# A change to a kernel

A Trainium2 kernel in Tile for eight cores. Each change is traced through the code before it is run; then its result is given, and at the end why.

## The inputs

From the reference program:

~~~python
D_MODEL = 1024
BATCH = 1
SEQ = 2048
DEPTH = 1
CTX_LEN = 256
GRID_W = 64
HG_HEADS = 8
HG_HEAD_DIM = 128
HG_WIDTH = HG_HEADS * HG_HEAD_DIM
CONV_GROUPS = 8
CONV_WIDTH = 1024
CONV_K = 3
MIX_WIDTH = HG_WIDTH + CONV_WIDTH
HG_COLS = 5 * HG_WIDTH
CONV_COLS = 4 * CONV_WIDTH
IN_COLS = HG_COLS + CONV_COLS
CHUNK = 64
EPS = 1e-6
kernel_name = 'hymba_hgrn2_shortconv_prefix_dit'
_drawn_inputs = setup_float32
def setup_float32(seed: int = 0) -> dict:
    key = jax.random.key(0)
    ks = jax.random.split(key, 13)
    f32 = jnp.float32
    x = jax.random.normal(ks[0], (BATCH, SEQ, D_MODEL), f32)
    c = jax.random.normal(ks[1], (BATCH, D_MODEL), f32)
    ctx = jax.random.normal(ks[2], (BATCH, CTX_LEN, D_MODEL), f32)
    c_ctx = jax.random.normal(ks[3], (D_MODEL,), f32)
    norm_w = 1.0 + 0.02 * jax.random.normal(ks[4], (DEPTH, D_MODEL), f32)
    w_ada = 0.5 * D_MODEL ** -0.5 * jax.random.normal(ks[5], (DEPTH, D_MODEL, 3 * D_MODEL), f32)
    b_ada = 0.02 * jax.random.normal(ks[6], (DEPTH, 3 * D_MODEL), f32)
    w_in = D_MODEL ** -0.5 * jax.random.normal(ks[7], (DEPTH, D_MODEL, IN_COLS), f32)
    hg_lb_logits = 0.1 * jax.random.normal(ks[8], (2, DEPTH + 1, HG_WIDTH), f32)
    hg_onorm_w = 1.0 + 0.02 * jax.random.normal(ks[9], (DEPTH, HG_HEAD_DIM), f32)
    conv_w = CONV_K ** -0.5 * jax.random.normal(ks[10], (DEPTH, CONV_K, CONV_WIDTH), f32)
    w_out = MIX_WIDTH ** -0.5 * jax.random.normal(ks[11], (DEPTH, MIX_WIDTH, D_MODEL), f32)
    final_norm_w = 1.0 + 0.02 * jax.random.normal(ks[12], (D_MODEL,), f32)
    return {'x': x, 'c': c, 'ctx': ctx, 'c_ctx': c_ctx, 'norm_w': norm_w, 'w_ada': w_ada,
            'b_ada': b_ada, 'w_in': w_in, 'hg_lb_logits': hg_lb_logits, 'hg_onorm_w': hg_onorm_w,
            'conv_w': conv_w, 'w_out': w_out, 'final_norm_w': final_norm_w}
def setup_float32(seed=0):
    import zlib
    import numpy as np
    out = dict(_drawn_inputs(seed))
    spreads = {}
    factors = {'ctx': 64.0,
     'c_ctx': 64.0,
     'norm_w': 6.53,
     'b_ada': 2.905,
     'hg_lb_logits': 33.684,
     'hg_onorm_w': 64.0,
     'final_norm_w': 8.357}
    for name, (base, spread) in spreads.items():
        noise = np.random.default_rng([zlib.crc32(name.encode()), seed]).standard_normal(out[name].shape)
        drawn = base * np.exp(spread * noise) if base else spread * noise
        out[name] = __import__('jax').numpy.asarray(drawn.astype(out[name].dtype))
    for name, factor in factors.items():
        out[name] = (out[name] * factor).astype(out[name].dtype)
    return out
def setup_inputs():
    return {k: jnp.asarray(v).astype(jnp.bfloat16) for k, v in setup_float32(0).items()}
~~~

## The kernel

This version passes the check below.

~~~python
from concourse import mybir
import concourse.bass as bass
from concourse.masks import make_identity
from concourse.libnrt import (
    PhysicalAddress,
    get_dma_mask_from_physical,
    logical_to_physical_core_id,
)
BF = mybir.dt.bfloat16
F32 = mybir.dt.float32
I32 = mybir.dt.int32
U16 = mybir.dt.uint16
A = mybir.AluOpType
AF = mybir.ActivationFunctionType
EPS = 1e-6
MESH = ("core_a", "core_b", "hbm")
GROUPS = [list(range(8))]
def input_shard_spec():
    return {
        "w_ada": (None, None, MESH),
        "b_ada": (None, MESH),
        "hg_lb_logits": (None, None, MESH),
        "conv_w": (None, None, MESH),
    }
def kernel(tc, ins, outs):
    nc = tc.nc
    out = outs[0]
    V, G, S, PE, SY = nc.vector, nc.gpsimd, nc.scalar, nc.tensor, nc.sync
    pid = SY.partition_id()
    with (
        tc.sbuf_pool(name="cst", bufs=1) as cst,
        tc.sbuf_pool(name="wk", bufs=1) as wk,
        tc.psum_pool(name="psum", bufs=2) as pp,
    ):
        def bank(tag, name, dt=F32, n=512):
            return pp.tile([128, n], dt, name=name, tag=tag)
        S.preload_act_table_set("silu_and_others")
        crow = cst.tile([19, 128], BF, name="crow")
        rows = cst.tile([16, 128], BF, name="rows")
        xo = [cst.tile([128, 1024], BF, name=f"xo{h}") for h in range(2)]
        xc = cst.tile([32, 1024], BF, name="xc", tag="xc")
        def load_x(h):
            for gg in range(2):
                SY.dma_start(out=xo[h][64 * gg:64 * gg + 64, :],
                             in_=ins["x"][0, bass.ds(pid * 64 + 512 * (2 * h + gg), 64), :])
        wada = cst.tile([128, 8, 384], BF, name="wada", tag="ycv0")
        wav = ins["w_ada"][0].rearrange("(k p) c -> p k c", p=128)
        S.dma_start(out=wada[:, 0:4], in_=wav[:, 0:4])
        load_x(0)
        SY.dma_start(out=wada[:, 4:8], in_=wav[:, 4:8])
        load_x(1)
        S.dma_start(out=crow[0:8, :], in_=ins["c"][0].rearrange("(k p) -> k p", p=128))
        S.dma_start(out=crow[8:16, :], in_=ins["c_ctx"][:].rearrange("(k p) -> k p", p=128))
        S.dma_start(out=crow[16:19, :], in_=ins["b_ada"][0].rearrange("(k p) -> k p", p=128))
        G.dma_start(out=rows[0:8, :], in_=ins["norm_w"][0].rearrange("(k p) -> k p", p=128))
        G.dma_start(out=rows[8:12, :], in_=ins["hg_lb_logits"][:, :, :].rearrange("a b p -> (a b) p"))
        G.dma_start(out=rows[12:15, :], in_=ins["conv_w"][0])
        G.dma_start(out=rows[15:16, :], in_=ins["hg_onorm_w"][:, :])
        W = [cst.tile([128, 8, 128], BF, name=f"W{j}", tag=f"W{j}") for j in range(9)]
        wv = ins["w_in"][0].rearrange("(k p) (j c) -> p j k c", p=128, j=9)
        wo = [None] + [cst.tile([128, 4, 1024], BF, name=f"wo{q_}") for q_ in range(1, 4)]
        wos = cst.tile([128, 4, 4, 128], BF, name="wos", tag="ycv0")
        woc = ins["w_out"][0].rearrange("(q k p) c -> p q k c", p=128, k=4)
        def load_w(j, after=None, k0=0):
            if after is not None:
                V.tensor_copy(out=W[j][0:1, k0, 0:1], in_=after)
            return SY.dma_start(out=W[j][:, k0:], in_=wv[:, j, k0:, bass.ds(pid * 128, 128)])
        load_w(2)
        SY.dma_start(out=xc[:], in_=ins["ctx"][0, bass.ds(pid * 32, 32), :])
        SY.dma_start(out=W[3][:, 0:4], in_=wv[:, 3, 0:4, bass.ds(pid * 128, 128)])
        ident = cst.tile([128, 128], BF, name="ident")
        make_identity(nc, ident[:])
        ones = cst.tile([128, 128], BF, name="ones")
        V.memset(ones[:], 1.0)
        mhalf = cst.tile([128, 4], F32, name="mhalf")
        V.memset(mhalf[:], -0.5)
        ip = cst.tile([128, 32], I32, name="ip")
        it = cst.tile([128, 32], I32, name="it")
        G.iota(ip[:], pattern=[[0, 32]], base=0, channel_multiplier=1)
        G.iota(it[:], pattern=[[1, 32]], base=0, channel_multiplier=0)
        startup = tc.manual_schedule(engines={mybir.EngineType.PE, mybir.EngineType.Activation,
                                              mybir.EngineType.DVE, mybir.EngineType.Pool})
        startup.__enter__()
        warm = bank("lv", "warm")
        def keep_warm(n, rhs):
            for _ in range(n):
                PE.matmul(warm[:, 0:rhs.shape[-1]], lhsT=ones[:], rhs=rhs, start=True, stop=True)
        ssq = cst.tile([128, 3, 2], F32, name="ssq")
        rr = cst.tile([128, 3], F32, name="rr")
        junk = cst.tile([128, 1024], BF, name="junk", tag="X0")
        hs = [cst.tile([128, 8, 2, 64], BF, name=f"hs{h}", tag=f"hs{h}") for h in range(2)] + [cst.tile([128, 8, 32], BF, name="hs2")]
        hT = [cst.tile([128, 8, 512 if g < 4 else 256], BF, name=f"hT{g}", tag=f"hT{g}") for g in range(5)]
        ada = cst.tile([128, 8, 6], F32, name="ada")
        cols = cst.tile([128, 35], F32, name="cols")
        ada1 = cst.tile([128, 3, 2], F32, name="ada1")
        sc = cst.tile([128, 2, 8], BF, name="sc")
        xs = xo + [xc]
        def sumsq(h):
            n, x = (128, xo[h]) if h < 2 else (32, xc)
            w = 512 if h == 0 else 1024
            S.activation(out=junk[0:n, 0:w], in_=x[:, 0:w], func=AF.Square, scale=1.0 / 32, accum_out=ssq[0:n, h, 0:1])
            if h:
                return
            V.scalar_tensor_tensor(out=junk[0:n, 512:1024], in0=x[:, 512:1024], scalar=1.0 / 1024, in1=x[:, 512:1024],
                                   op0=A.mult, op1=A.mult, accum_out=ssq[0:n, h, 1:2])
        def rsq(h):
            n = 128 if h < 2 else 32
            sl = slice(h, h + 1)
            G.tensor_scalar(out=rr[0:n, sl], in0=ssq[0:n, h, 0:1], scalar1=ssq[0:n, h, 1:2] if h == 0 else 0.0,
                            scalar2=EPS, op0=A.add, op1=A.add)
            G.tensor_tensor(out=rr[0:n, sl], in0=rr[0:n, sl], in1=mhalf[0:n, 0:1], op=A.pow)
        def spread(h):
            n = 128 if h < 2 else 32
            dg = dgs[h] = wk.tile([128, 128], BF, name="dg", tag="dg", bufs=2)
            V.tensor_scalar(out=dg[0:n, 0:n], in0=ident[0:n, 0:n], scalar1=rr[0:n, h:h + 1], scalar2=None, op0=A.mult)
        dgs = {}
        def normalise(h):
            n = 128 if h < 2 else 32
            dg = dgs[h]
            for b in range(2):
                pt = bank("pj" if h == 0 else "cj" if h == 1 else "tp", f"pt{h}b{b}")
                for k in range(4):
                    PE.matmul(pt[:, k * n:(k + 1) * n], lhsT=xs[h][:, (4 * b + k) * 128:(4 * b + k + 1) * 128],
                              rhs=dg[0:n, 0:n], start=True, stop=True)
                o = hs[h][:, 4 * b:4 * b + 4]
                if h < 2:
                    o = o.rearrange("p k g t -> p (k g t)")
                else:
                    o = o.rearrange("p k t -> p (k t)")
                if b == 0 and h != 1:
                    V.tensor_copy(out=o, in_=pt[:, 0:4 * n])
                else:
                    S.activation(out=o, in_=pt[:, 0:4 * n], func=AF.Copy)
        def share(g):
            src = hs[g // 2][:, :, g % 2, :] if g < 4 else hs[2][:]
            if g < 2:
                return [cc.remote_dma_broadcast_einops(hT[g][:, 4 * i:4 * i + 4], src[:, 4 * i:4 * i + 4],
                                                       remote_sem=cc.sems[(g, 9 + g)[i]], repeat="R p k t -> S p k (R t)")
                        for i in range(2)]
            return cc.remote_dma_broadcast_einops(hT[g][:], src, remote_sem=cc.sems[g], repeat="R p k t -> S p k (R t)")
        def arrive(g, inc):
            if g < 2:
                for i in range(2):
                    cc.wait_inc(cc.sems[(g, 9 + g)[i]], inc[i], acquire=[hT[g][:, 4 * i:4 * i + 4]])
            else:
                cc.wait_inc(cc.sems[g], inc, acquire=[hT[g][:]])
        def modulate(g):
            v = 0 if g < 4 else 1
            for k in range(8):
                x = hT[g][:, k]
                if g == 0 and k > 6:
                    S.activation(out=x, in_=x, func=AF.Identity, scale=gs[:, v, k:k + 1], bias=sh[:, v, k:k + 1])
                else:
                    (G if g == 4 else V).tensor_scalar(out=x, in0=x, scalar1=gs[:, v, k:k + 1], scalar2=sh[:, v, k:k + 1],
                                    op0=A.mult, op1=A.add)
        acc = tc.collective(replica_groups=GROUPS, shared_outs=[ada[:]] + [t[:] for t in hT + wo[1:]], sems=11)
        cc = acc.__enter__()
        pc0 = bank("tp", "pc0", BF, 1024)
        PE.transpose(pc0[:, 0:19], crow[:, :], ident[0:19, 0:19])
        S.activation(out=sc[:].rearrange("p a k -> p (a k)"), in_=pc0[:, 0:16], func=AF.Silu)
        sumsq(0)
        V.tensor_copy(out=cols[:, 32:35], in_=pc0[:, 16:19])
        rsq(0)
        spread(0)
        normalise(0)
        pada = bank("tp", "pada")
        for b in range(3):
            for k in range(8):
                PE.matmul(pada[:, 2 * b:2 * b + 2], lhsT=wada[:, k, b * 128:(b + 1) * 128],
                          rhs=sc[:, :, k], start=(k == 0), stop=(k == 7))
        V.tensor_tensor(out=ada1[:], in0=pada[:, 0:6].rearrange("p (b v) -> p b v", b=3),
                        in1=cols[:, 32:35].unsqueeze(2).broadcast_to([128, 3, 2]), op=A.add)
        sumsq(1)
        inc = cc.remote_dma_broadcast_einops(
            ada[:], ada1[:].rearrange("p b v -> p (b v)"), remote_sem=cc.sems[5], repeat="R p f -> S p R f")
        i0 = share(0)
        load_w(3, hs[0][0:1, 7, 0, 0:1], 4)
        keep_warm(4, xo[0][:, 0:512])
        pcol = bank("lv", "pcol", BF, 1024)
        PE.transpose(pcol[:, 0:16], rows[:, :], ident[0:16, 0:16])
        V.tensor_copy(out=cols[:, 16:32], in_=pcol[:, 0:16])
        rsq(1)
        spread(1)
        cc.wait_inc(cc.sems[5], inc, acquire=[ada[:]])
        adav = ada[:].rearrange("p r (b v) -> p v (r b)", v=2)
        gs = cst.tile([128, 2, 8], F32, name="gs")
        sh = cst.tile([128, 2, 8], F32, name="sh")
        for v in range(2):
            V.scalar_tensor_tensor(out=gs[:, v, :], in0=adav[:, v, 8:16], scalar=1.0,
                                   in1=cols[:, 16:24], op0=A.add, op1=A.mult)
            V.tensor_copy(out=sh[:, v, :], in_=adav[:, v, 0:8])
        normalise(1)
        i1, i2 = share(1), share(2)
        keep_warm(1, xo[1][:, 0:512])
        arrive(0, i0)
        modulate(0)
        load_w(0, hs[1][0:1, 7, 0, 0:1])
        fa = cst.tile([128, 2], F32, name="fa")
        fb = cst.tile([128, 2], F32, name="fb")
        dl = cst.tile([128, 2], F32, name="dl")
        lg = cols[:, 24:28].rearrange("p (a b) -> p a b", b=2)
        V.tensor_tensor(out=dl[:], in0=lg[:, :, 0], in1=lg[:, :, 1], op=A.subtract)
        S.activation(out=dl[:], in_=dl[:], func=AF.Tanh, scale=0.5)
        V.tensor_scalar(out=fb[:], in0=dl[:], scalar1=-0.25, scalar2=0.25, op0=A.mult, op1=A.add)
        V.tensor_scalar(out=fa[:], in0=dl[:], scalar1=0.25, scalar2=0.75, op0=A.mult, op1=A.add)
        i3 = share(3)
        load_w(1, hT[0][0:1, 0, 0:1])
        arrive(1, i1)
        modulate(1)
        V.tensor_scalar(out=ip[:], in0=ip[:], scalar1=31, scalar2=None, op0=A.bitwise_and)
        V.tensor_tensor(out=ip[:], in0=ip[:], in1=it[:], op=A.bitwise_xor)
        masks = cst.tile([128, 5, 32], U16, name="masks")
        for l in range(5):
            V.tensor_scalar(out=masks[:, l, :], in0=ip[:], scalar1=float(1 << l), scalar2=None, op0=A.is_ge)
        startup.__exit__(None, None, None)
        for j in (4, 7, 5, 8, 6):
            wl = load_w(j, hT[1][0:1, 0, 0:1])
        V.tensor_copy(out=wos[0:1, 0, 0, 0:1], in_=hT[1][0:1, 0, 0:1])
        for q_ in range(4):
            SY.dma_start(out=wos[:, q_], in_=woc[:, q_, :, bass.ds(pid * 128, 128)])
        fnw = {n: cst.tile([128, 1024 // n], BF, name=f"fnw{n}") for n in (2, 4)}
        with tc.issue_after(wl.ins):
            for n in (2, 4):
                for c in range(n):
                    SY.dma_start(out=fnw[n][128 // n * c:128 // n * (c + 1), :],
                                 in_=ins["final_norm_w"][1024 // n * c:1024 // n * (c + 1)].unsqueeze(0).broadcast_to([128 // n, 1024 // n]))
        gcol = cst.tile([128, 1], F32, name="gcol")
        SY.dma_start(out=gcol[:], in_=ada[:].rearrange("p r f -> p (r f)")[:, bass.ds(pid * 2 + 32, 1)])
        NCH = (8, 8, 2)
        th, T, T16, K, Q, q, VT = [], [], [], [], [], [], []
        KA = cst.tile([128, 2, 2, 128, 8], BF, name="KA", tag="KA")
        QA = cst.tile([128, 2, 2, 128, 8], BF, name="QA", tag="QA")
        for h in range(3):
            n = NCH[h]
            T.append([cst.tile([128, 2, 128 >> l, n], F32, name=f"T{h}{l}", tag=f"T{n}_{l}", bufs=2 if l == 7 else 1) for l in range(8)])
            th.append([T[h][0][:, d] for d in range(2)])
            T16.append([cst.tile([128, 2, 128 >> l, n], BF, name=f"Tb{h}{l}", tag=f"Tb{n}_{l}") for l in range(7)])
            K.append(KA[:, h] if h < 2 else cst.tile([128, 2, 128, n], BF, name="K2"))
            VT.append(cst.tile([128, n, 128], BF, name=f"VT{h}"))
            if h < 2:
                Q.append(QA[:, h])
                q.append(cst.tile([128, 128, n], BF, name=f"q{h}", tag="q", bufs=2))
        def place(g):
            return (g // 2, 4 * (g % 2), 4) if g < 4 else (2, 0, 2)
        pend, ready, turn = [], [], [0]
        def block(name, steps, evac):
            turn[0] ^= 1
            tag = ("pj", "cj")[turn[0]]
            while sum(t == tag for t, _, _ in pend) > 1:
                flush(1)
            ps = bank(tag, name)
            for u in steps(ps):
                u()
                yield
            pend.append((tag, name, lambda: evac(ps)))
        def flush(n=None):
            for _ in range(len(pend) if n is None else n):
                _, name, ev = pend.pop(0)
                ev()
                ready.append(name)
        def cols_of(j, g):
            n = 512 if g < 4 else 256
            def steps(ps):
                return [lambda k=k: PE.matmul(ps[:, 0:n], lhsT=W[j][:, k, :], rhs=hT[g][:, k, :],
                                              start=(k == 0), stop=(k == 7)) for k in range(8)]
            return steps
        def zblock(g, d):
            h, c0, n = place(g)
            def evac(ps):
                f = th[h][d][:, :, c0:c0 + n]
                S.activation(out=f.rearrange("p t c -> p c t"),
                             in_=ps[:, 0:128 * n].rearrange("p (c t) -> p c t", t=128), func=AF.Tanh, scale=0.5)
                S.activation(out=f, in_=f, func=AF.Identity, scale=fb[:, d:d + 1], bias=fa[:, d:d + 1])
            return block(f"z{g}{d}", cols_of(2 + d, g), evac)
        def qblock(g):
            h, c0, n = place(g)
            def evac(ps):
                S.activation(out=q[h][:, :, c0:c0 + n].rearrange("p t c -> p c t"),
                             in_=ps[:].rearrange("p (c t) -> p c t", t=128), func=AF.Copy)
            return block(f"q{g}", cols_of(0, g), evac)
        def vblock(g):
            h, c0, n = place(g)
            def steps(ps):
                def unit(i, k0):
                    for k in range(k0, k0 + 4):
                        PE.matmul(ps[:, i * 128:(i + 1) * 128], lhsT=hT[g][:, k, 128 * i:128 * i + 128],
                                  rhs=W[1][:, k, :], start=(k == 0), stop=(k == 7))
                return [lambda i=i, k0=k0: unit(i, k0) for i in range(n) for k0 in (0, 4)]
            def evac(ps):
                S.activation(out=VT[h][:, c0:c0 + n, :].rearrange("p c v -> p (c v)"), in_=ps[:, 0:128 * n], func=AF.Copy)
            return block(f"v{g}", steps, evac)
        def kprep(h):
            for d in range(2):
                V.tensor_scalar(out=K[h][:, d], in0=th[h][d], scalar1=-1.0, scalar2=1.0, op0=A.mult, op1=A.add)
        def tree(h, eng=None):
            for l in range(7):
                src = T[h][l][:].rearrange("p d (b e) c -> p (d b) e c", e=2)
                G.tensor_tensor(out=T[h][l + 1][:].rearrange("p d b c -> p (d b) c"),
                                in0=src[:, :, 0, :], in1=src[:, :, 1, :], op=A.mult)
                if eng is not None and l < 6:
                    eng.tensor_copy(out=T16[h][l + 1][:], in_=T[h][l + 1][:])
        def cast(h, l):
            if l > 6:
                return
            S.activation(out=T16[h][l][:], in_=T[h][l][:], func=AF.Copy)
        def scale_blocks(h, l, arr, d, e):
            n, c = NCH[h], 1 << l
            x = arr[:, :, :, :].rearrange("p m (b e i) c -> p m b e i c", e=2, i=c)
            t = T16[h][l][:].rearrange("p d (b e) c -> p d b e c", e=2)
            dT, dA = d
            nb = 64 >> l
            a = x[:, dA, :, e]
            return V.tensor_tensor(out=a, in0=a,
                            in1=t[:, dT, :, 1 - e, :].unsqueeze(2).broadcast_to([128, nb, c, n]), op=A.mult)
        def update_k(h, l):
            scale_blocks(h, l, K[h], (0, 0), 0)
            scale_blocks(h, l, K[h], (1, 1), 1)
        def update_q(h, l):
            scale_blocks(h, l, Q[h], (0, 1), 1)
            scale_blocks(h, l, Q[h], (1, 0), 0)
        def interleaved(arr, l, j, ch):
            c = 1 << l
            full = arr[:]
            pstride = full.ap[0][0]
            off = full.offset + (32 * j) * 8 + ch
            return bass.AP(full.tensor, off, [[pstride, 128], [2 * c * 8, 16 // c], [128 * 8 + c * 8, 2], [8, c]])
        def merged(arr, l):
            c = 1 << l
            full = arr[:]
            x = cst.tile([128, 128, 8], BF, name="X", tag=f"X{l % 2}")
            S.activation(
                out=x[:].rearrange("p (b e i) c -> p b e (i c)", e=2, i=c), func=AF.Copy,
                in_=bass.AP(full.tensor, full.offset,
                            [[full.ap[0][0], 128], [2 * c * 8, 64 // c], [128 * 8 + c * 8, 2], [1, 8 * c]]))
            return x
        At = []
        def intra(h, nfs):
            At.append(cst.tile([128, 8, 128], BF, name=f"At{h}"))
            at = At[h]
            D = wk.tile([128, 8, 32], BF, name="D", tag="D", bufs=2)
            kd = cst.tile([128, 128, 8], BF, name="kd", tag="xc")
            V.tensor_tensor(out=kd[:], in0=K[h][:, 0], in1=K[h][:, 1], op=A.add)
            flush()
            if h:
                fill(8)
            ps = bank("lv", f"lvd{h}")
            for ch in range(8):
                for j in range(4):
                    b = slice(32 * j, 32 * j + 32)
                    PE.matmul(ps[b, 32 * ch:32 * ch + 32], lhsT=kd[:, b, ch], rhs=q[h][:, b, ch],
                              start=True, stop=True, tile_position=(0, 32 * j))
            x = merged(K[h], 0)
            if h == 0:
                cast(h, 1)
            S.activation(out=D[:].rearrange("p c t -> p (c t)"), in_=ps[:, 0:256], func=AF.Copy)
            V.tensor_tensor(out=Q[h][:, 1], in0=q[h][:], in1=T16[h][0][:, 0], op=A.mult)
            V.tensor_tensor(out=Q[h][:, 0], in0=q[h][:], in1=T16[h][0][:, 1], op=A.mult)
            for l in range(5):
                nf = nfs[l]
                update_k(h, l)
                flush()
                if h == 0:
                    cast(h, l + 2)
                xn = merged(K[h], l + 1) if l < 4 else None
                fill(nf)
                ps = bank("lv", f"lv{l}h{h}")
                for ch in range(8):
                    for j in range(4):
                        PE.matmul(ps[32 * j:32 * j + 32, 32 * ch:32 * ch + 32], lhsT=x[:, 32 * j:32 * j + 32, ch],
                                  rhs=interleaved(Q[h], l, j, ch), start=True, stop=True, tile_position=(0, 32 * j))
                V.copy_predicated(out=D[:], mask=masks[:, l, :].unsqueeze(1).broadcast_to([128, 8, 32]),
                                  data=ps[:, 0:256].rearrange("p (c t) -> p c t", t=32))
                update_q(h, l)
                x = xn
                yield l
            for j in range(4):
                b = slice(32 * j, 32 * j + 32)
                V.tensor_copy(out=at[b, :, b], in_=D[b, :, :])
            flush()
            fill(nfs[5])
            ps = bank("lv", f"lv5h{h}")
            for ch in range(8):
                for j in range(4):
                    b = slice(32 * j, 32 * j + 32)
                    o = slice(32 * (j ^ 1), 32 * (j ^ 1) + 32)
                    PE.matmul(ps[b, 32 * ch:32 * ch + 32], lhsT=K[h][:, j & 1, b, ch], rhs=Q[h][:, (j & 1) ^ 1, o, ch],
                              start=True, stop=True, tile_position=(0, 32 * j))
            for j in range(4):
                b = slice(32 * j, 32 * j + 32)
                o = slice(32 * (j ^ 1), 32 * (j ^ 1) + 32)
                S.activation(out=at[b, :, o], in_=ps[b, 0:256].rearrange("p (c t) -> p c t", t=32), func=AF.Copy)
            update_k(h, 5)
            update_q(h, 5)
            yield 5
            flush()
            fill(nfs[6])
            ps = bank("lv", f"lv6h{h}")
            for ch in range(8):
                for j in range(4):
                    b = slice(32 * j, 32 * j + 32)
                    e = j // 2
                    o = slice(64 * (1 - e), 64 * (1 - e) + 64)
                    PE.matmul(ps[b, 64 * ch:64 * ch + 64], lhsT=K[h][:, e, b, ch], rhs=Q[h][:, 1 - e, o, ch],
                              start=True, stop=True, tile_position=(0, 32 * j))
            for e in range(2):
                b = slice(64 * e, 64 * e + 64)
                o = slice(64 * (1 - e), 64 * (1 - e) + 64)
                S.activation(out=at[b, :, o], in_=ps[b, :].rearrange("p (c t) -> p c t", t=64), func=AF.Copy)
            update_k(h, 6)
            update_q(h, 6)
            yield 6
        KT = [cst.tile([128, 2, n, 128], BF, name=f"KT{h}", tag=f"KT{n}", bufs=1 if n == 2 else 2) for h, n in enumerate(NCH)]
        def ktrans(h):
            n = NCH[h]
            for d in range(2):
                ps = bank("tp", f"kt{h}{d}", BF, 1024)
                for ch in range(n):
                    PE.transpose(ps[:, ch * 128:(ch + 1) * 128], K[h][:, d, :, ch], ident[:])
                o = KT[h][:, d].rearrange("p c k -> p (c k)")
                if d == 0:
                    S.activation(out=o, in_=ps[:, 0:128 * n], func=AF.Copy)
                else:
                    V.tensor_copy(out=o, in_=ps[:, 0:128 * n])
        St = [[cst.tile([128, 8, 128], BF, name=f"St{d}{h}") for h in range(2)] for d in range(2)]
        sctx = cst.tile([128, 2, 128], BF, name="sctx")
        def state(d, c):
            return St[d][c // 8][:, c % 8, :]
        h_done = [False]
        def ubank(d, chunks):
            ps = bank(("tp", "lv" if h_done[0] else "tp")[d], f"u{d}c{chunks[0]}")
            for i, c in enumerate(chunks):
                h, ch = (2, c - 16) if c >= 16 else (c // 8, c % 8)
                PE.matmul(ps[:, 128 * i:128 * i + 128], lhsT=KT[h][:, d, ch, :], rhs=VT[h][:, ch, :], start=True, stop=True)
            return ps
        def decay(d, c):
            h, ch = (2, c - 16) if c >= 16 else (c // 8, c % 8)
            return T[h][7][:, d, 0, ch:ch + 1]
        def ctx_states():
            for d in range(2):
                order = ((16, 17), (17, 16))[d]
                ps = ubank(d, order)
                V.tensor_copy(out=sctx[:, d, :], in_=ps[:, 0:128])
                V.scalar_tensor_tensor(out=state(d, 0 if d == 0 else 15), in0=sctx[:, d, :], scalar=decay(d, order[1]),
                                       in1=ps[:, 128:256], op0=A.mult, op1=A.add)
        def chain(plan):
            banks = [ubank(d, ch) for d, ch in plan]
            for i in range(4):
                for (d, ch), ps in zip(plan, banks):
                    c = ch[i]
                    nx = c + 1 if d == 0 else c - 1
                    if 0 <= nx <= 15:
                        V.scalar_tensor_tensor(out=state(d, nx), in0=state(d, c), scalar=decay(d, c),
                                               in1=ps[:, 128 * i:128 * i + 128], op0=A.mult, op1=A.add)
        yhg = [cst.tile([128, 8, 64], BF, name=f"yhg{g}") for g in range(4)]
        ycv = [cst.tile([128, 8, 64], BF, name=f"ycv{g}", tag="ycv0" if g == 2 else f"ycv{g}") for g in range(4)]
        sg = [cst.tile([128, 512], BF, name=f"sg{g}", tag=f"sg{g}") for g in range(4)]
        def slot(y, g):
            return y[g][:]
        def byrank(a):
            return a.rearrange("p (r i) -> p r i", i=64)
        def outputs(g):
            h, c0 = g // 2, 4 * (g % 2)
            po = bank("lv", f"po{g}")
            for i in range(4):
                ch, c = c0 + i, 4 * g + i
                o = po[:, i * 128:(i + 1) * 128]
                PE.matmul(o, lhsT=VT[h][:, ch, :], rhs=At[h][:, ch, :], start=True, stop=False)
                PE.matmul(o, lhsT=state(0, c), rhs=Q[h][:, 1, :, ch], start=False, stop=False)
                PE.matmul(o, lhsT=state(1, c), rhs=Q[h][:, 0, :, ch], start=False, stop=True)
            sq = wk.tile([128, 512], BF, name="sq", tag="sq", bufs=2)
            S.activation(out=sq[:], in_=po[:], func=AF.Square)
            yield
            p2 = bank("tp", f"pss{g}")
            for i in range(4):
                PE.matmul(p2[:, i:i + 1], lhsT=sq[:, 128 * i:128 * i + 128], rhs=ones[:, 0:1], start=True, stop=True)
            r4 = wk.tile([128, 4], F32, name="r4", tag="r4", bufs=2)
            V.tensor_scalar(out=r4[:], in0=p2[:, 0:4], scalar1=1.0 / 128, scalar2=EPS, op0=A.mult, op1=A.add)
            G.tensor_tensor(out=r4[:], in0=r4[:], in1=mhalf[:], op=A.pow)
            yield
            d4 = wk.tile([128, 4, 128], BF, name="d4", tag="d4", bufs=2)
            for i in range(4):
                V.tensor_scalar(out=d4[:, i, :], in0=ident[:], scalar1=r4[:, i:i + 1], scalar2=None, op0=A.mult)
            yield
            pr = bank("tp", f"pr{g}")
            PE.matmul(pr[:], lhsT=ones[:], rhs=d4[:].rearrange("p i t -> p (i t)"), start=True, stop=True)
            rs_ = wk.tile([128, 512], BF, name="rs_", tag="sq", bufs=2)
            S.activation(out=rs_[:], in_=pr[:], func=AF.Copy)
            yield
            y1 = wk.tile([128, 512], BF, name="y1", tag="y1", bufs=1)
            V.scalar_tensor_tensor(out=y1[:], in0=po[:], scalar=cols[:, 31:32], in1=rs_[:], op0=A.mult, op1=A.mult)
            V.tensor_tensor(out=slot(yhg, g), in0=byrank(y1[:]), in1=byrank(sg[g][:]), op=A.mult)
        up = [cst.tile([128, 8, 66], BF, name=f"up{i}") for i in range(2)]
        for u in up:
            V.memset(u[:, :, 0:1], 0.0)
            V.memset(u[:, :, 65:66], 0.0)
        def conv(g):
            cg = wk.tile([128, 512], BF, name="cg", tag="cg", bufs=2)
            sl = wk.tile([128, 512], BF, name="sl", tag="sl", bufs=2)
            u = up[g % 2]
            a = [wk.tile([128, 8, 64], BF, name=f"cva{t}", tag=f"cva{t}", bufs=1) for t in range(3)]
            def e_cg(ps):
                S.activation(out=cg[:], in_=ps[:], func=AF.Copy)
            def e_h(ps):
                V.tensor_tensor(out=u[:, :, 1:65], in0=ps[:].rearrange("p (r w) -> p r w", w=64),
                                in1=cg[:].rearrange("p (r w) -> p r w", w=64), op=A.mult)
                for t in range(2):
                    S.activation(out=a[t][:], in_=u[:, :, t:t + 64], func=AF.Copy, scale=cols[:, 28 + t:29 + t])
                V.tensor_scalar(out=a[2][:], in0=u[:, :, 2:66], scalar1=cols[:, 30:31], scalar2=None, op0=A.mult)
            def e_gate(ps):
                S.activation(out=sl[:], in_=ps[:], func=AF.Silu)
                V.tensor_tensor(out=a[0][:], in0=a[0][:], in1=a[1][:], op=A.add)
                V.tensor_tensor(out=a[0][:], in0=a[0][:], in1=a[2][:], op=A.add)
            def e_bg(ps):
                bv = wk.tile([128, 512], BF, name="bv", tag="bv", bufs=2)
                V.tensor_tensor(out=bv[:], in0=ps[:], in1=a[0][:].rearrange("p r w -> p (r w)"), op=A.mult)
                V.tensor_tensor(out=slot(ycv, g), in0=byrank(bv[:]), in1=byrank(sl[:]), op=A.mult)
                if g < 2 and not opened:
                    held.append(g)
                else:
                    send(1, g)
            for j, ev in ((7, e_cg), (5, e_h), (8, e_gate), (6, e_bg)):
                yield from block(f"c{j}g{g}", cols_of(j, g), ev)
        def gate(g):
            def evac(ps):
                S.activation(out=sg[g][:], in_=ps[:], func=AF.Silu)
            return block(f"g{g}", cols_of(4, g), evac)
        yart = [[cst.tile([128, 2, 8, 64], BF, name=f"yar{b}{h}", tag=f"W{2 * b + h}") for h in range(2)] for b in range(2)]
        yar = [[yart[b][g // 2][:, g % 2] for g in range(4)] for b in range(2)]
        incs = {}
        opened, held = [], []
        def link(b, g):
            if b == 1 and g < 2:
                return fcc, fcc.sems[4 + g]
            return ycc, ycc.sems[4 * b + g]
        def send(b, g):
            c, sem = link(b, g)
            incs[b, g] = c.remote_dma_broadcast_einops(yar[b][g][:], (yhg, ycv)[b][g][:], remote_sem=sem,
                                                       rearrange="R p S f -> S p R f")
        def recv(b, g):
            c, sem = link(b, g)
            c.wait_inc(sem, incs[b, g], acquire=[yar[b][g][:]])
        order = tc.manual_schedule(engines={mybir.EngineType.PE, mybir.EngineType.Activation,
                                            mybir.EngineType.Pool, mybir.EngineType.DVE})
        order.__enter__()
        def work():
            first = [zblock(0, 0), zblock(0, 1)]
            for _ in range(2):
                for it in first:
                    for _ in range(4):
                        next(it)
                        yield
            for it in first:
                for _ in it:
                    yield
            for g, d in ((1, 0), (1, 1), (2, 0), (2, 1)):
                yield from zblock(g, d)
            for g in (0, 1):
                yield from qblock(g)
            for g, d in ((3, 0), (3, 1)):
                yield from zblock(g, d)
            for g in (2, 3):
                yield from qblock(g)
            for d in range(2):
                yield from zblock(4, d)
            for g in (0, 1, 4, 2, 3):
                yield from vblock(g)
            for g in (2, 3, 0, 1):
                yield from gate(g)
            for g in (2, 3, 0, 1):
                yield from conv(g)
        stream = work()
        def fill(n):
            return [next(stream, "end") for _ in range(n)][-1] != "end"
        def until(name):
            while name not in ready:
                if not any(nm == name for _, nm, _ in pend):
                    next(stream, None)
                else:
                    flush()
        pcs, s2s = {}, {}
        def tiles(p):
            return 2 if p[1] is None else 4
        def opart(p, b):
            g, sub = p
            nt = tiles(p)
            m, w = 128 // nt, 1024 // nt
            lo = 0 if sub is None else 32 * sub
            h, gg = g // 2, g % 2
            first = p not in pcs
            if first:
                pcs[p] = bank("lv" if h else ("cj", "pj")[g], f"pc{g}{sub}")
            def mm(lhsT, rhs, start, stop):
                for c in range(nt):
                    PE.matmul(pcs[p][m * c:m * c + m, 0:w], lhsT=lhsT, rhs=rhs(slice(w * c, w * c + w)),
                              start=start, stop=stop, tile_position=(0, m * c))
            if first:
                mm(ident[:, 64 * gg + lo:64 * gg + lo + m], lambda cs: xo[h][:, cs], True, False)
                yield
            for r in range(8):
                mm(yar[b][g][:, r, lo:lo + m], lambda cs: wo[2 * b + r // 4][:, r % 4, cs], False, r == 7 and not first)
                yield
        def square(p):
            w = 1024 // tiles(p)
            s2 = s2s[p] = wk.tile([128, 2], F32, name="s2", tag="s2", bufs=2)
            S.activation(out=junk2[:, 0:w], in_=pcs[p][:, 0:w], func=AF.Square, accum_out=s2[:, 0:1])
        def final(p):
            return fin[p[0]][:] if p[1] is None else fin[p[0]][:, p[1]]
        def finish(p):
            w, s2 = 1024 // tiles(p), s2s[p]
            pq = bank("tp", f"pq{p[0]}{p[1]}")
            PE.matmul(pq[:, 0:1], lhsT=fold[tiles(p)][:], rhs=s2[:, 0:1], start=True, stop=True)
            V.tensor_scalar(out=s2[:, 1:2], in0=pq[:, 0:1], scalar1=1.0 / 1024, scalar2=EPS, op0=A.mult, op1=A.add)
            G.tensor_tensor(out=s2[:, 1:2], in0=s2[:, 1:2], in1=mhalf[:, 0:1], op=A.pow)
            V.scalar_tensor_tensor(out=final(p)[:, 0, :], in0=pcs[p][:, 0:w], scalar=s2[:, 1:2], in1=fnw[tiles(p)][:],
                                   op0=A.mult, op1=A.mult)
        def collect(p):
            g, sub = p
            nt = tiles(p)
            m = 128 // nt
            r_ = fcc.sems[(2, 3, 0, 1)[g] if not sub else 6 + g]
            for arm in tc.SwitchCoreId([mybir.EngineType.Pool], n=128):
                r = arm.logical % 8
                base = arm.logical - r
                t = logical_to_physical_core_id(base)
                pa = PhysicalAddress.from_phys(t)
                mask = get_dma_mask_from_physical(int(arm) % 128, t)
                if r:
                    fcc.remote_dma(final(p)[:, r, :], final(p)[:, 0, :], remote_sem=r_, pid=pa.pnc, routing_id=pa.rid,
                                   dma_engine_mask=mask)
                else:
                    tot = sum(bin(get_dma_mask_from_physical(logical_to_physical_core_id(base + s), t)).count("1")
                              for s in range(1, 8))
                    fcc.wait_inc(r_, tot, acquire=[final(p)])
                    if p == (1, 1):
                        for c in range(2, nt):
                            store(G, p, c)
            with tc.If(pid == 0):
                for c in range(2 if p == (1, 1) else nt):
                    store(SY, p, c)
        def store(eng, p, c):
            nt, w = tiles(p), 1024 // tiles(p)
            o = out[0, 512 * p[0]:512 * p[0] + 512, w * c:w * c + w].rearrange("(r s i) j -> s i r j", s=nt // 2, r=8)[p[1] or 0]
            eng.dma_start(out=o, in_=final(p)[128 // nt * c:128 // nt * (c + 1), :, :])
        def drive(it, n=None):
            k = 0
            while (n is None or k < n) and next(it, "end") != "end":
                k += 1
        until("z10")
        sumsq(2)
        rsq(2)
        arrive(2, i2)
        modulate(2)
        until("z11")
        cast(0, 0)
        kprep(0)
        tree(0)
        spread(2)
        arrive(3, i3)
        modulate(3)
        until("q0")
        normalise(2)
        i4 = share(4)
        arrive(4, i4)
        modulate(4)
        until("q1")
        started = False
        for l in intra(0, (8, 8, 8, 8, 10, 10, 12)):
            if not started and l >= 4 and "z31" in ready:
                started = True
                kprep(1)
                G.tensor_copy(out=T16[1][0][:], in_=T[1][0][:])
                tree(1, G)
        until("q3")
        assert started
        wo[0] = cst.tile([128, 4, 1024], BF, name="wo0", tag="T8_0")
        dgf = wk.tile([128, 128], BF, name="dgf")
        gbc = cst.tile([128, 128], BF, name="gbc")
        for l in intra(1, (8,) * 7):
            if l == 0:
                until("z41")
                kprep(2)
                cast(2, 0)
                tree(2, G)
                ktrans(0)
            if l == 1:
                V.tensor_scalar(out=dgf[:], in0=ident[:], scalar1=gcol[:, 0:1], scalar2=None, op0=A.mult)
                for k in range(2):
                    update_k(2, k)
            if l == 2:
                pg = bank("tp", "pg")
                PE.matmul(pg[:, 0:128], lhsT=ones[:], rhs=dgf[:], start=True, stop=True)
                S.activation(out=gbc[:], in_=pg[:, 0:128], func=AF.Copy)
                for k in range(2, 5):
                    update_k(2, k)
            if l == 3:
                for k in range(5, 7):
                    update_k(2, k)
                V.tensor_tensor(out=wos[:].rearrange("p q k c -> p (q k) c"), in0=wos[:].rearrange("p q k c -> p (q k) c"),
                                in1=gbc[:].unsqueeze(1).broadcast_to([128, 16, 128]), op=A.mult)
                iw = [cc.remote_dma_broadcast_einops(wo[q_][:], wos[:, q_], remote_sem=cc.sems[5 + q_],
                                                     repeat="R p k c -> S p k (R c)") for q_ in (1, 2, 3)]
                for q_ in (1, 2, 3):
                    cc.wait_inc(cc.sems[5 + q_], iw[q_ - 1], acquire=[wo[q_][:]])
            if l == 4:
                ktrans(2)
                until("v3")
            if l == 5:
                ctx_states()
            if l == 6:
                chain([(0, (0, 1, 2, 3))])
        flush()
        fill(9)
        flush()
        acc.__exit__(None, None, None)
        ybl = tc.collective(replica_groups=GROUPS, shared_outs=[yart[0][0][:], yart[0][1][:], yart[1][1][:], wo[0][:]], sems=9)
        ycc = ybl.__enter__()
        iw0 = ycc.remote_dma_broadcast_einops(wo[0][:], wos[:, 0], remote_sem=ycc.sems[8], repeat="R p k c -> S p k (R c)")
        ktrans(1)
        fill(8)
        flush()
        chain([(0, (4, 5, 6, 7))])
        fill(4)
        h_done[0] = True
        chain([(1, (15, 14, 13, 12)), (0, (8, 9, 10, 11))])
        flush()
        fill(6)
        chain([(1, (11, 10, 9, 8)), (0, (12, 13, 14, 15))])
        flush()
        fill(6)
        fill(4)
        h_done[0] = False
        def rest():
            for c in ((7, 6, 5, 4), (3, 2, 1, 0)):
                chain([(1, c)])
                yield
        def run(gens, nf):
            gens = list(gens)
            while gens:
                for it in list(gens):
                    if next(it, "end") == "end":
                        gens.remove(it)
                        continue
                    flush()
                    fill(nf)
        until("g1")
        run([outputs(2), outputs(3), rest()], 3)
        send(0, 2)
        send(0, 3)
        fill(4)
        run([outputs(0), outputs(1)], 3)
        send(0, 0)
        send(0, 1)
        ycc.wait_inc(ycc.sems[8], iw0, acquire=[wo[0][:]])
        fold = {n: cst.tile([128, 128], F32, name=f"fold{n}", tag=t) for n, t in ((2, "X0"), (4, "hs0"))}
        junk2 = cst.tile([128, 512], BF, name="junk2", tag="X1")
        for c in range(2):
            V.tensor_copy(out=fold[2][:, 64 * c:64 * c + 64], in_=ident[:, 0:64])
            V.tensor_tensor(out=fold[2][:, 64 * c:64 * c + 64], in0=fold[2][:, 64 * c:64 * c + 64], in1=ident[:, 64:128], op=A.add)
        for c in range(4):
            V.tensor_tensor(out=fold[4][:, 32 * c:32 * c + 32], in0=fold[2][:, 0:32], in1=fold[2][:, 32:64], op=A.add)
        until("c6g3")
        for b, g in ((0, 2), (1, 2), (0, 3), (0, 0), (0, 1), (1, 3)):
            recv(b, g)
        ybl.__exit__(None, None, None)
        fin = [cst.tile([128, 2, 8, 256] if g < 2 else [128, 8, 512], BF, name=f"fin{g}", tag=("KA", "QA", "hT2", "hT3")[g])
               for g in range(4)]
        with tc.collective(replica_groups=GROUPS, shared_outs=[yart[1][0][:]] + [t[:] for t in fin], sems=8) as fcc:
            opened.append(1)
            for g in held:
                send(1, g)
            until("c6g0")
            fill(4)
            for b in (0, 1):
                drive(opart((2, None), b))
            square((2, None))
            last = (2, None)
            if fill(5):
                finish(last)
                collect(last)
                last = None
            until("c6g1")
            recv(1, 0)
            recv(1, 1)
            for p in ((3, None), (0, 0), (0, 1), (1, 0), (1, 1)):
                for b in (0, 1):
                    it = opart(p, b)
                    if b == 0 and last is not None:
                        drive(it, 5 if p[1] is None else 8)
                        finish(last)
                        collect(last)
                    drive(it)
                square(p)
                last = p
            finish(last)
            collect(last)
        order.__exit__(None, None, None)
~~~

## The check

Each version is built for the chip and then run in the instruction-level simulator with its race detector on. The run must end, and the outputs must be finite and agree with the reference within bounds. A version can fail by a data race, a semaphore race, a deadlock, NaN or inf, wrong values, a read of memory that it has not written, or a refusal by the build. The simulator fills memory that was never written with NaN and refuses most reads of bytes that still belong to an earlier tile. Tile gives a tile its slot at its first write; tiles of one tag take their slots in the order in which the code first writes them, while other ready work may be reordered; a deadlock over slots is found when the kernel is built.

## Change 1, to the kernel above

~~~diff
--- before.py
+++ after.py
@@ -67,7 +67,7 @@
             return SY.dma_start(out=W[j][:, k0:], in_=wv[:, j, k0:, bass.ds(pid * 128, 128)])
         load_w(2)
         SY.dma_start(out=xc[:], in_=ins["ctx"][0, bass.ds(pid * 32, 32), :])
-        SY.dma_start(out=W[3][:, 0:4], in_=wv[:, 3, 0:4, bass.ds(pid * 128, 128)])
+        load_w(3)
         ident = cst.tile([128, 128], BF, name="ident")
         make_identity(nc, ident[:])
         ones = cst.tile([128, 128], BF, name="ones")
@@ -162,6 +162,8 @@
         V.tensor_copy(out=cols[:, 32:35], in_=pc0[:, 16:19])
         rsq(0)
         spread(0)
+        sumsq(1)
+        rsq(1)
         normalise(0)
         pada = bank("tp", "pada")
         for b in range(3):
@@ -170,16 +172,9 @@
                           rhs=sc[:, :, k], start=(k == 0), stop=(k == 7))
         V.tensor_tensor(out=ada1[:], in0=pada[:, 0:6].rearrange("p (b v) -> p b v", b=3),
                         in1=cols[:, 32:35].unsqueeze(2).broadcast_to([128, 3, 2]), op=A.add)
-        sumsq(1)
         inc = cc.remote_dma_broadcast_einops(
             ada[:], ada1[:].rearrange("p b v -> p (b v)"), remote_sem=cc.sems[5], repeat="R p f -> S p R f")
         i0 = share(0)
-        load_w(3, hs[0][0:1, 7, 0, 0:1], 4)
-        keep_warm(4, xo[0][:, 0:512])
-        pcol = bank("lv", "pcol", BF, 1024)
-        PE.transpose(pcol[:, 0:16], rows[:, :], ident[0:16, 0:16])
-        V.tensor_copy(out=cols[:, 16:32], in_=pcol[:, 0:16])
-        rsq(1)
         spread(1)
         cc.wait_inc(cc.sems[5], inc, acquire=[ada[:]])
         adav = ada[:].rearrange("p r (b v) -> p v (r b)", v=2)
@@ -190,8 +185,11 @@
                                    in1=cols[:, 16:24], op0=A.add, op1=A.mult)
             V.tensor_copy(out=sh[:, v, :], in_=adav[:, v, 0:8])
         normalise(1)
+        keep_warm(5, xo[0][:, 0:512])
+        pcol = bank("lv", "pcol", BF, 1024)
+        PE.transpose(pcol[:, 0:16], rows[:, :], ident[0:16, 0:16])
+        V.tensor_copy(out=cols[:, 16:32], in_=pcol[:, 0:16])
         i1, i2 = share(1), share(2)
-        keep_warm(1, xo[1][:, 0:512])
         arrive(0, i0)
         modulate(0)
         load_w(0, hs[1][0:1, 7, 0, 0:1])
~~~

### Trace

1. The hunks in order.
 - `load_w(3)` replaces the half load `W[3][:, 0:4]`: tag W3, all eight k, on the SY queue.
 - `sumsq(1)` and `rsq(1)` move ahead of `normalise(0)`: `junk` (tag X0), `ssq[:, 1]`, `rr[:, 1]`.
 - `sumsq(1)`, the second-half `load_w(3, ..., 4)`, `keep_warm(4, ...)`, the `pcol` transpose, its copy to `cols[:, 16:32]` and `rsq(1)` leave their old places.
 - After `normalise(1)`: `keep_warm(5, xo[0])`, `pcol` (tag lv), the transpose and the copy to `cols[:, 16:32]`.
 - `keep_warm(1, xo[1])` after `share(1), share(2)` goes.

2. W[3]. `load_w(3)` with `after=None`, `k0=0` issues `SY.dma_start(out=W[3][:, 0:], in_=wv[:, 3, 0:, ...])`, 128 x 8 x 128, the same form as `load_w(2)`. All eight k are written before `zblock(g, 1)` reads `W[2 + 1]`. The removed `V.tensor_copy` into `W[3][0:1, 4, 0:1]` only delayed the second half. Closed.

3. Early `sumsq(1)`. It reads `xo[1]`, loaded by `load_x(1)`, and writes `junk[0:128, 0:1024]` and `ssq[0:128, 1, 0:1]`; `h` is 1, so it returns before the Vector half. Does `junk` clash with the Vector write `junk[0:n, 512:1024]` from `sumsq(0)`? Both are tracked accesses of one tile, so a wait orders them. `rsq(1)` reads `ssq[0:n, 1, 0:1]` with scalar 0.0, and `mhalf`, set earlier. `rr[:, 1]` is a column apart from `rr[:, 0]`. Closed.

4. Engine order around that. Scalar now runs silu, Square of xo[0], Square of xo[1], then the `normalise(0)` b=1 evacuation. Does Square on xo[1] wait on anything later in the program? No: it waits on `load_x(1)`, which depends on no compute, and on the `junk` writes of `sumsq(0)`, which stand before it. No cycle.

5. `cols[:, 16:32]`. Which reads come before the moved write? After `cc.wait_inc(cc.sems[5], ...)` the loop over v runs `V.scalar_tensor_tensor(out=gs[:, v, :], in0=adav[:, v, 8:16], scalar=1.0, in1=cols[:, 16:24], ...)`. In the changed code this stands before `normalise(1)`, and the copy `V.tensor_copy(out=cols[:, 16:32], in_=pcol[:, 0:16])` stands after `normalise(1)`.

6. Could something else have written columns 16 to 23? `cols` is a `cst` tile `[128, 35]`, under its own name. Its writes are `cols[:, 32:35]` from `pc0` and `cols[:, 16:32]` from `pcol`. At the time of the gs loop only 32:35 is written. No memset covers it.

7. Could scheduling repair it? Dependencies come from the order in which accesses are traced: the gs read precedes the write, so the later copy becomes a write after a read and must wait for it. `startup = tc.manual_schedule(...)` also names DVE among its engines, and both instructions are on Vector. The read therefore happens first on every schedule, for v = 0 and v = 1, eight columns each on 128 partitions.

8. What does the read see? The tile's slot is taken at its first write, `cols[:, 32:35]`, so the tile is allocated; its bytes 64 to 95 per partition have never been written. The simulator fills them with NaN. It may object to the read itself, or let NaN flow: gs becomes (ada + 1) * NaN, and `modulate(0)` would give NaN in hT[0]. Either way the first event is that `in1=cols[:, 16:24]` operand. Is it an uninitialised read or NaN by class? The check says that refusal of a read is for bytes still owned by an earlier tile; never-written memory is filled with NaN. Could the slot's bytes belong to an earlier tile? `cols` has a tag of its own in a bufs=1 pool, so no. The NaN then turns up in the output of the Vector instruction.

9. Other users of `cols[:, 16:32]`: `lg = cols[:, 24:28]`, `cols[:, 28 + t]`, `cols[:, 30:31]`, `cols[:, 31:32]` all follow the copy. Fine.

10. PSUM tag lv: `warm`, then `pcol`, two buffers. The last `warm` write now precedes `pcol`, and the later `warm` use is gone. The transpose writes BF into a BF bank, 16 columns, from `rows`. `keep_warm(5, xo[0])` reads `[128, 512]`, written long before. Closed.

11. `share(1)` still follows `normalise(1)`; `spread(1)` reads `rr[:, 1]`, written earlier. No semaphore count changes: `inc`, `i0`, `i1`, `i2` are issued in the same order.

12. Weighing: one fault, certain on every schedule: gs is computed from `cols[:, 16:24]` before `pcol` is copied there. The forecast is a failure at that operand, with NaN reaching gs and then hT the likely report; a report as a read of unwritten memory is the near alternative.

Verdict before the run: it produces NaN or inf (chance of passing: 2 in 100).

### Result

The version read memory that it had not written, or went out of bounds.

~~~text
concourse.bass_interp.WorkerFailure: Worker process crashed during simulation: 1 (exit code 1), 2 (exit code 1), 3 (exit code 1), 4 (exit code 1), 5 (exit code 1), 6 (exit code 1), 7 (exit code 1), 8 (exit code 1)
Worker 1 raised RuntimeError: Attempt to read data for sbuf tensor cols_169 (id: 42) accessed memory that's uninitialized
(The other workers' errors are in this exception's `raised`, and on stderr.)
~~~

## Trying a fix

Step 5 finds this fault. `cols_169` in the message is the tile `cols`, and the uninitialized bytes are `cols[:, 16:24]`, read for `gs`. A repair must write them first; moving the `pcol` lines before the loop keeps the rest of the change.

~~~diff
--- before.py
+++ after.py
@@ -176,4 +176,7 @@
             ada[:], ada1[:].rearrange("p b v -> p (b v)"), remote_sem=cc.sems[5], repeat="R p f -> S p R f")
         i0 = share(0)
+        pcol = bank("lv", "pcol", BF, 1024)
+        PE.transpose(pcol[:, 0:16], rows[:, :], ident[0:16, 0:16])
+        V.tensor_copy(out=cols[:, 16:32], in_=pcol[:, 0:16])
         spread(1)
         cc.wait_inc(cc.sems[5], inc, acquire=[ada[:]])
@@ -187,7 +190,4 @@
         normalise(1)
         keep_warm(5, xo[0][:, 0:512])
-        pcol = bank("lv", "pcol", BF, 1024)
-        PE.transpose(pcol[:, 0:16], rows[:, :], ident[0:16, 0:16])
-        V.tensor_copy(out=cols[:, 16:32], in_=pcol[:, 0:16])
         i1, i2 = share(1), share(2)
         arrive(0, i0)
~~~

The copy now precedes both `gs` reads on Vector, and its transpose needs only `rows` and `ident`, so no cycle arises. The new risk is tag lv: `pcol` is first written before `warm`, yet two buffers hold both. The early `sumsq(1)` and `rsq(1)` and the full `load_w(3)` stay and could hide a second fault, but their inputs are all written earlier, so a pass is likely. Chance of passing: 93 in 100.

The patched version passed the check.

The pass confirms the cause: with the transpose and copy ahead of the `gs` loop, each read of `cols` finds written columns. It is a cure and adds no wait beyond that order; the patched version was not run on a chip. It gives up only the late place of the `pcol` lines. The moved `keep_warm(5, ...)` and the early `sumsq(1)` and `rsq(1)` passed with it, and no run tested them alone. No other place needs mending.

## Why change 1 failed

The rule is write before read; it comes from the code and from the simulator's refusal. In the original kernel the `pcol` transpose and copy stood before `cc.wait_inc(cc.sems[5], ...)`, hence before the loop, and that place alone protected the read. A chip would be harmed too (not run): `gs` would be built from whatever SBUF held, and `modulate` scales with it.

The trace in hindsight. The cause was found; the form of the failure was not. Steps 5 to 7 decided it and hold. Step 8 is false in "The NaN then turns up in the output of the Vector instruction": the simulator stopped at the read itself, so no output arose from it. Its ground, that refusal is only for bytes of an earlier tile, does not hold either, since bytes never written were refused. Step 12 repeats the error in "with NaN reaching gs and then hT the likely report" and names the true report as the near alternative. The verdict's class, NaN or inf, is wrong for the same reason; its forecast of a failure is right. The patched version passed with only the `pcol` lines moved, so the other hunks hid no second fault that this check finds.

To carry over. When a PE transpose and its copy into a shared column tile are moved later, list every reader of those columns on the way and check that each still follows the copy; here the refused event is the read of never-written bytes itself.
